# A change to a kernel

A Trainium2 kernel in raw Bass. Each change is traced through the code before it is run; then its result is given, and at the end why.

## The inputs

From the reference program:

~~~python
D_MODEL = 2048
BATCH = 1
SEQ = 256
DEPTH = 1
DEC_BATCH = 8
DEC_SEQ = 4
PAST_LEN = 256
PAGE_SIZE = 128
GDN_HEADS = 8
GDN_DK = 128
GDN_DV = 128
GDN_CONV = 4
GDN_CHUNK = 64
GDN_QK_W = GDN_HEADS * GDN_DK
GDN_V_W = GDN_HEADS * GDN_DV
DSA_HEADS = 8
DSA_KV_HEADS = 2
DSA_HEAD_DIM = 128
IDX_HEADS = 8
IDX_DIM = 64
IDX_SCALE = IDX_HEADS ** -0.5 * IDX_DIM ** -0.5
DSA_TOPK = 256
Q_BLOCK = 128
ROPE_THETA = 500000.0
ROPE_FRACTION = 4
D_FF = 5632
FFN_CONV = 3
NORM_EPS = 1e-6
kernel_name = "hybrid_gdn_dsa_convffn_decode_step"
~~~

The reference program's inputs, by name, type and shape:

~~~text
x_prompt: float32 [1, 256, 2048]
x_sample: float32 [8, 4, 2048]
c_prompt: float32 [1, 2048]
c_sample: float32 [8, 2048]
cache_k: float32 [1, 20, 128, 2, 128]
cache_v: float32 [1, 20, 128, 2, 128]
cache_idx_k: float32 [1, 20, 128, 64]
page_table: int32 [8, 2]
state_gdn: float32 [1, 8, 8, 128, 128]
state_gdn_conv: float32 [1, 8, 3, 3072]
state_ffn_conv: float32 [1, 8, 2, 11264]
w_ada: float32 [1, 2048, 12288]
b_ada: float32 [1, 12288]
g_norm1: float32 [1, 2048]
w_in: float32 [1, 2048, 10328]
w_gdn_conv: float32 [1, 4, 3072]
a_log: float32 [1, 8]
dt_bias: float32 [1, 8]
g_gdn_norm: float32 [1, 128]
w_gdn_out: float32 [1, 1024, 2048]
w_dsa_out: float32 [1, 1024, 2048]
w_o: float32 [1, 2048, 2048]
g_norm2: float32 [1, 2048]
w_up: float32 [1, 2048, 11264]
w_ffn_conv: float32 [1, 3, 11264]
b_ffn_conv: float32 [1, 11264]
w_down: float32 [1, 5632, 2048]
g_final: float32 [2048]
~~~

## The kernel

This version passes the check below. Parts that the changes do not touch are left out, as marked.

~~~python
from contextlib import ExitStack
import numpy as np
import concourse.bass as bass
from concourse import mybir
P = 128
D_MODEL, SEQ, DB, TS = 2048, 256, 8, 4
PAGE, PAST, NPOOL = 128, 256, 20
H, DK, CONV = 8, 128, 4
QH, KV, HD = 8, 2, 128
IH, ID = 8, 64
D_FF, FCONV = 5632, 3
ROPE_THETA, EPS = 500000.0, 1e-6
NS = DB * TS
N = SEQ + NS
NC = 1 + DB
NCP = NC + NC % 2
KT = D_MODEL // P
KS, CT = 4, 2
SLOT = KS * CT * P
RAW, RAW_A = 8, 4
RING, RING_A = 4, 2
QKV_T, Z_T, DSA_T = 3 * H, H, 16
FT = D_FF // P
FC = 4
NCH = FT // FC
HB = 4
LV = 7
# ... lines 28 to 32 left out
HI_F = (FCONV - 1) * DB
# ... lines 34 to 36 left out
V_GF = V_G2 + KT
V_WC = V_GF + KT
V_WF = V_WC + CONV * QKV_T
V_BF = V_WF + FCONV * 2 * FT
V_GN = V_BF + 2 * FT
V_ALL = V_GN + 1
PHASES = [("ada1", 2 * KT // CT * (KT // KS)), ("small", KT // KS), ("qkv", QKV_T // CT * (KT // KS)), ("z", Z_T // CT * (KT // KS)),
          ("dsa", DSA_T // CT * (KT // KS)), ("ada2", 4 * KT // CT * (KT // KS)),
          ("out", (KT // CT) * (2 * (KT // KS) + 2 * (H // KS))), ("wo", KT // CT * (KT // KS)),
          ("ffn", NCH * 2 * FC // CT * (KT // KS) + (NCH - 1) * KT // CT), ("last", KT // CT)]
BASE = {}
_b = 0
for _n, _c in PHASES:
# ... lines 50 to 55 stand in the diff
    c["ident"] = np.eye(P, dtype=f)
    c["ones"] = np.ones((P, P), f)
    j, i = np.meshgrid(np.arange(P), np.arange(P), indexing="ij")
    c["incl"] = (i >= j).astype(f)
    c["lev"] = np.stack([((i >> (l + 1)) == (j >> (l + 1))) & (((i >> l) & 1) == 1) & (((j >> l) & 1) == 0)
                         for l in range(LV)], 1).astype(f)
    js, is_ = np.meshgrid(np.arange(NS), np.arange(NS), indexing="ij")
    same = (js % DB) == (is_ % DB)
    tj, ti = js // DB, is_ // DB
    s = np.zeros((P, 4, NS), f)
# ... lines 66 to 77 left out
    for n, d in enumerate((HD, ID)):
        rot = d // 4
        half = rot // 2
# ... lines 81 to 108 left out
def decoder_step(nc, A, O):
    f32, f32r, i32 = mybir.dt.float32, mybir.dt.float32r, mybir.dt.int32
    ALU, ACT, AX = mybir.AluOpType, mybir.ActivationFunctionType, mybir.AxisListType
    ds = bass.ds
    ctx = ExitStack()
    with ctx:
        base0 = ((nc.sbuf_base + 31) // 32) * 32
        class Place:
            def __init__(self, at):
                self.at = at
            def take(self, name, shape, dt=f32):
                size = 4 * int(np.prod(shape[1:]))
                t = nc.alloc_sbuf_tensor_at(name, shape, dt, offset=self.at)
                self.at += (size + 31) // 32 * 32
                return t
# ... lines 124 to 137 left out
        vec = fixed.take("vec", [P, V_ALL])
        ada = fixed.take("ada", [P, 6 * KT, NC])
# ... lines 140 to 153 left out
        raw = [raw_a[:, r, :, :] for r in range(RAW_A)] + [raw_b[:, r, :, :] for r in range(RAW - RAW_A)]
# ... lines 155 to 157 left out
        pl = Place(rest_at)
# ... lines 159 to 202 left out
        gq = Place(tail_at)
# ... lines 204 to 241 left out
        dt_ = Place(tail_at)
# ... lines 243 to 261 left out
        assert du.at <= dsa_at + DSA_T * N * 4
        p_t = dt_.take("p_t", [P, 3, P])
        pn = dt_.take("pn", [NS, NS])
        pn_t = dt_.take("pn_t", [P, NS])
        o_n = dt_.take("o_n", [P, 2, P])
        o_ns = dt_.take("o_ns", [NS, P])
        rot_t = dt_.take("rot_t", [P, N])
        mp = Place(qkv_at + 2 * 4 * QH * N)
        mix = mp.take("mix_hi", [P, KT, N], f32r)
        mix_lo = mp.take("mix_lo", [P, KT, N], f32r)
# ... lines 272 to 287 stand in the diff
            return ctx.enter_context(nc.semaphore(name))
        raw_in = [sem(f"raw_in{i}") for i in range(RAW)]
        raw_free = [sem(f"raw_free{i}") for i in range(RAW)]
        hi_ready = sem("hi_ready")
        lo_ready, lo_dve = sem("lo_ready"), sem("lo_dve")
        ring_free = sem("ring_free")
        cond_cp = sem("cond_cp")
        cond_done = sem("cond_done")
        grp_free = [sem(f"grp_free{i}") for i in range(4)]
        c_in = sem("c_in")
        const_in, x_in, x_back, out_done = sem("const_in"), sem("x_in"), sem("x_back"), sem("out_done")
        c_ready = sem("c_ready")
        sq_ready, sq_used, ssq_ready, rs_ready = sem("sq_ready"), sem("sq_used"), sem("ssq_ready"), sem("rs_ready")
        h_t, h_hi_ready, h_lo_ready = sem("h_t"), sem("h_hi_ready"), sem("h_lo_ready")
        conv_y, conv_used = sem("conv_y"), sem("conv_used")
        small_done = sem("small_done")
        row_dve, row_act, row_tr = sem("row_dve"), sem("row_act"), sem("row_tr")
        G = {n: sem("gdn_" + n) for n in (
            "sq ssq rowm bc nrm br qk gram kt e d t1 t1t x xs dt t kss ra rt rs u us kend qkd sa S1 ks ssm rb sb o "
            "sin spout ssout dve").split()}
        X = {n: sem("dsa_" + n) for n in (
# ... lines 309 to 322 stand in the diff
        def grp(name, sets, g, i=0, per=0):
            return g % sets, gbase[name][g % sets] + g // sets + i * (per // sets)
        stretches, uses = [], [0] * RAW
        for first, end, size in ((0, BASE["ada2"], RAW), (BASE["ada2"], BASE["out"], RAW_A), (BASE["out"], NSLOTS, RAW)):
            stretches.append((first, end, size, list(uses)))
            for s_ in range(end - first):
                uses[s_ % size] += 1
        def raw_at(name, j, i=0, per=0):
            s_ = BASE[name] + j
            first, _, size, before = next(t for t in stretches if t[0] <= s_ < t[1])
            return (s_ - first) % size, before[(s_ - first) % size] + (s_ - first) // size + i * (per // size)
# ... lines 334 to 345 stand in the diff
            eng.wait_ge(raw_free[r], use + 2)
        GA, XA = 3, 1
        assert (GA * H + XA * QH) * CT == 4 * KT
        def split_at(name, j, i=0, per=0):
            s_ = BASE[name] + j
            return s_ % (RING_A if BASE["ada2"] <= s_ < BASE["out"] else RING), s_ + i * per
        LO_DVE = BASE["small"] // 2
        block = ctx.enter_context(nc.Block())
        @block.sync
        def _(sp):
            def load(r, use, slot):
# ... lines 357 to 362 stand in the diff
                    for r in range(size):
                        if r == RAW_A:
# ... lines 365 to 376 stand in the diff
                sp.dma_start(O["y"][:, k0 * N:k1 * N], x[:, k0:k1, :].rearrange("p k n -> p (k n)")).then_inc(out_done, 16)
            sp.wait_ge(out_done, 16 * (7 + 4))
            sp.wait_ge(G["spout"], 16 * (H + 1))
            sp.wait_ge(G["ssout"], 16 * (H + 1))
        @block.gpsimd
        def _(pool):
            for r in range(RAW):
                pool.sem_inc(raw_free[r], 1)
            pool.sem_inc(ring_free, RING)
            pool.sem_inc(sq_used, 2)
            pool.sem_inc(h_lo_ready, HB)
            def lo(name, j, i=0, per=0):
                r, _ = raw_at(name, j, i, per)
                q, cnt = split_at(name, j, i, per)
                pool.wait_ge(hi_ready, cnt + 1)
                nc.gpsimd.tensor_tensor(rest[r], raw[r], w_hi[q].bitcast(f32), ALU.subtract).then_inc(lo_ready, 1)
            def h_rest(base):
                with pool.Fori(0, KT // HB) as i:
                    for s_ in range(HB):
                        pool.wait_ge(h_hi_ready, i * HB + base + s_ + 1)
                        k = i * HB + s_
                        nc.gpsimd.tensor_tensor(h_lo[:, ds(k, 1), :].rearrange("p k n -> p (k n)"), hf[:, s_, :],
                                                h_hi[:, ds(k, 1), :].rearrange("p k n -> p (k n)").bitcast(f32),
                                                ALU.subtract).then_inc(h_lo_ready, 1)
# ... lines 401 to 405 left out
            nc.gpsimd.tensor_tensor(cact[:, :, 1, :], c_f[:, :, :], cact[:, :, 0, :].bitcast(f32), ALU.subtract).then_inc(c_ready, 1)
# ... lines 407 to 422 left out
        def _(act):
            A_ = nc.scalar.activation
            act.sem_inc(conv_used, 2)
            for g_ in range(4):
                act.sem_inc(grp_free[g_], 1)
            act.dma_start(c_f[:, :, :].rearrange("p k n -> p (k n)"), A["c"]).then_inc(c_in, 16)
            act.dma_start(consts[:, :], A["consts"]).then_inc(const_in, 16)
            act.dma_start(vec[:, :], A["vec"]).then_inc(const_in, 16)
            act.dma_start(heads_v[:, :], A["heads_v"]).then_inc(const_in, 16)
            act.dma_start(x[:, :, :].rearrange("p k n -> p (k n)"), A["x"]).then_inc(x_in, 16)
            act.dma_start(ptab[:, :], A["ptab"]).then_inc(X["load"], 16)
            def hi(name, j, i=0, per=0):
                r, use = raw_at(name, j, i, per)
                q, cnt = split_at(name, j, i, per)
                act.wait_ge(raw_in[r], use * 16 + 16)
                act.wait_ge(ring_free, cnt + 1 + (RING - RING_A if name == "ada2" else 0))
                A_(w_hi[q], raw[r], ACT.Copy).then_inc(hi_ready, 1)
# ... lines 440 to 442 left out
            A_(cact[:, :, 0, :], c_f[:, :, :], ACT.Copy).then_inc(c_ready, 1)
            def squares_of(n, i, s_, tile_done=None, before=0):
                if tile_done is not None:
                    act.wait_ge(tile_done, i * 2 + (before + s_ + 1))
                act.wait_ge(sq_used, i * 2 + n * KT + s_ + 1)
                A_(sq[:, s_, :], x[:, ds(i * 2 + s_, 1), :].rearrange("p k n -> p (k n)"),
                   ACT.Square).then_inc(sq_ready, 1)
            def rms(n):
# ... lines 451 to 455 left out
                A_(rsb[:, :], rsb[:, :], ACT.Exp, scale=-0.5).then_inc(rs_ready, 1)
            def h_round(base):
                with act.Fori(0, KT // HB) as i:
                    for s_ in range(HB):
                        act.wait_ge(h_t, i * HB + base + s_ + 1)
                        A_(h_hi[:, ds(i * HB + s_, 1), :].rearrange("p k n -> p (k n)"), hf[:, s_, :],
                           ACT.Copy).then_inc(h_hi_ready, 1)
# ... lines 463 to 468 left out
            act.wait_ge(const_in, 48)
# ... lines 470 to 474 left out
            act.dma_start(cst[:, :, 0:HI_S], A["gdn_hist"].rearrange("p (t n) -> p t n", t=QKV_T)).then_inc(const_in, 16)
            LA = 4
            def silu_tiles(g, i=0, per=0):
                for c in range(CT):
                    n = g * CT + c
                    t = i * (per * CT) + n
                    act.wait_ge(conv_y, t + 1)
# ... lines 482 to 508 left out
            def z_tiles(g, i=0, per=0):
                bs, _ = grp("z", 2, g)
# ... lines 511 to 540 left out
            def norms(n, m):
# ... lines 542 to 549 left out
                for c in range(3):
                    last = A_(br[:, c, :], bank[4 + c][:, 0:N], ACT.Copy)
# ... lines 552 to 555 left out
            with act.Fori(0, H) as h:
# ... lines 557 to 561 left out
                for l in range(1, LV):
# ... lines 563 to 565 left out
                    A_(x_p[:, :, :].rearrange("p c n -> p (c n)"), bank[4][:, 0:2 * P], ACT.Copy).then_inc(G["xs"], 1)
                    hi("ada2", l + 2, h, 4 * GA)
                for c in range(2):
# ... lines 569 to 571 left out
                    A_(r_p[:, :], bank[6][:, 0:P], ACT.Copy).then_inc(G["rs"], 1)
# ... lines 573 to 575 left out
                    A_(u_p[:, :], bank[6][:, 0:P], ACT.Copy).then_inc(G["us"], 1)
                    hi("ada2", LV + 2 + c, h, 4 * GA)
                act.wait_ge(G["o"], h + 1)
                act.dma_start(O["state_p"][ds(h, 1), :, :].rearrange("h p n -> (h p) n"), st_p[:, :]).then_inc(G["spout"], 16)
# ... lines 580 to 592 left out
            def gather(b, g):
                pid = act.value_load(ptab[0:1, 2 * b + g:2 * b + g + 1], min_val=0, max_val=NPOOL - 1)
                u = ID * (b % 2)
                act.dma_start(ik_c[u:u + ID, b // 2, PAGE * g:PAGE * (g + 1)],
                              A["cik"][ds(pid, 1), :, :].rearrange("s p n -> (s p) n")).then_inc(X["load"], 16)
                act.dma_start(kt_c[:, b, :, PAGE * g:PAGE * (g + 1)],
                              A["ck"][ds(pid, 1), :, :].rearrange("s p (k n) -> (s p) k n", k=KV)).then_inc(X["load"], 16)
                act.dma_start(v_c[:, b, g, :],
                              A["cv"][ds(pid, 1), :, :].rearrange("s p n -> (s p) n")).then_inc(X["load"], 16)
# ... lines 602 to 604 left out
            act.dma_start(O["k"], dsa[:, QH:QH + KV, :].rearrange("p k n -> p (k n)")).then_inc(out_done, 16)
            act.dma_start(O["v"], dsa[:, QH + KV:QH + 2 * KV, :].rearrange("p k n -> p (k n)")).then_inc(out_done, 16)
            act.dma_start(O["ik"], ikk[0:ID, :]).then_inc(out_done, 16)
# ... lines 608 to 612 left out
            A_(vtok_s[0:NS, :], bank[5][0:NS, 0:KV * HD], ACT.Copy).then_inc(X["vtd"], 1)
            for n in range(3 * IH):
                act.wait_ge(X["idx"], n + 1)
# ... lines 616 to 624 left out
            def sparse_head(h, last):
                j0 = 4 * GA * H
# ... lines 627 to 634 left out
                A_(p_t[:, :, :].rearrange("p c n -> p (c n)"), bank[5][:, 0:3 * P], ACT.Copy).then_inc(X["pts"], 1)
# ... lines 636 to 641 left out
            def gate_tiles(which, i, g0):
                bs, _ = grp("out", 4, 4 * g0 + which)
                wait_group(act, "out", 4 * g0 + which, i, 8)
                act.wait_ge(mix_done, i * 2 + g0 + 1)
                for c in range(CT):
                    last = A_(sg[:, which, c, :], bank[2 * bs + c][:, 0:N], ACT.Sigmoid)
                last.then_inc(g_sig, 1)
                act.wait_ge(g_sig, (i * 2 + g0) * 2 + which + 1)
                act.sem_inc(grp_free[bs], 1)
            act.wait_ge(out_done, 16 * 5)
            act.wait_ge(X["end"], QH)
            for j in range(LA):
                hi("out", j)
            def out_body(i, hold=0):
                for g0 in range(2):
                    for j in range(4):
                        hi("out", LA + 12 * g0 + j, i, 24)
                    gate_tiles(0, i, g0)
                    for j in range(4, 8):
                        hi("out", LA + 12 * g0 + j, i, 24)
                    gate_tiles(1, i, g0)
                    for j in range(8, 12):
                        hi("out", LA + 12 * g0 + j, i, 24)
            with act.Fori(0, 4) as i:
                out_body(i)
# ... lines 667 to 672 stand in the diff
                    for s_ in range(2):
                        squares_of(1, (j - 11) // 4, s_, x_done)
            for g in range(6, KT // 2):
                for s_ in range(2):
                    squares_of(1, g, s_, x_done)
# ... lines 678 to 718 stand in the diff
            V = nc.vector
            T_, S_, STT, CP = V.tensor_tensor, V.tensor_scalar, V.scalar_tensor_tensor, V.tensor_copy
            row = lambda a: a.rearrange("p k n -> p (k n)")
            def cond_copy(name, g, sets, i=0, per=0):
                wait_group(dve, name, g, i, per)
                CP(cond_t[:, :], bank[2 * (g % sets)][0:2 * NCP, 0:CT * P]).then_inc(cond_cp, 1)
            def cond_bias(name, g, sets, i=0, per=0):
                n0 = g + (2 * KT // CT if name == "ada2" else 0)
                dve.wait_ge(cond_done, i * per + (n0 + 1))
                t = i * (per * CT) + n0 * CT
                T_(ada[:, ds(t, CT), :], bank[2 * (g % sets) + 1][:, 0:CT * NCP].rearrange("p (c n) -> p c n", c=CT)[:, :, 0:NC],
                   vec[:, ds(t + V_BADA, CT)].unsqueeze(2).to_broadcast([P, CT, NC]), ALU.add).then_inc(grp_free[g % sets], 1)
            dve.sem_inc(mix_done, 1)
            def ada1_pair(first, i=0):
                for g in (first, first + 1):
                    for j in (4 * g + 1, 4 * g + 3):
                        r, _ = raw_at("ada1", j, i, 8)
                        q, n = split_at("ada1", j, i, 8)
                        dve.wait_ge(hi_ready, n + 1)
                        T_(rest[r], raw[r], w_hi[q].bitcast(f32), ALU.subtract).then_inc(lo_dve, 1)
# ... lines 739 to 741 left out
                    if g == 0:
                        dve.wait_ge(const_in, 48)
# ... lines 744 to 751 left out
            def scale_shift(n, sub):
# ... lines 753 to 757 left out
                with dve.Fori(0, KT // HB) as i:
# ... lines 759 to 770 left out
                    for s_ in range(HB):
                        k = i * HB + s_
                        sh = row(ada[:, ds(k + 3 * sub * KT, 1), :])
                        T_(hf[:, s_, SEQ:].rearrange("p (t b) -> p t b", b=DB), ht[:, s_, SEQ:].rearrange("p (t b) -> p t b", b=DB),
                           sh[:, 1:NC].unsqueeze(1).to_broadcast([P, TS, DB]), ALU.add).then_inc(h_t, 1)
# ... lines 776 to 779 left out
            dve.wait_ge(const_in, 64)
            def conv(psum, c, src, y, st, tile, tap0, taps, hist, ntile, keep):
                CP(src[:, c, taps - 1:taps - 1 + SEQ], psum[:, 0:SEQ])
                CP(row(st[:, ds(tile, 1), hist:hist + NS]), psum[:, SEQ:N])
                dve.drain()
                for w_ in range(taps):
                    wc = vec[:, ds(tile + (tap0 + w_ * ntile), 1)]
                    sp_ = src[:, c, w_:w_ + SEQ]
                    ss_ = row(st[:, ds(tile, 1), DB * w_:DB * w_ + NS])
                    if w_ == 0:
                        S_(y[:, c, 0:SEQ], sp_, wc, None, ALU.mult)
                        S_(y[:, c, SEQ:], ss_, wc, None, ALU.mult)
                        CP(row(keep[:, ds(tile, 1), :]), src[:, c, SEQ:SEQ + taps - 1])
                    else:
                        STT(y[:, c, 0:SEQ], sp_, wc, y[:, c, 0:SEQ], ALU.mult, ALU.add)
                        last = STT(y[:, c, SEQ:], ss_, wc, y[:, c, SEQ:], ALU.mult, ALU.add)
                    if w_ < taps - 1:
                        dve.drain()
                return last
            bs, _ = grp("small", 1, 0)
# ... lines 800 to 805 left out
            dve.sem_inc(grp_free[bs], 1)
            dve.sem_inc(small_done, 1)
            with dve.Fori(0, 6) as i:
                for g in range(2):
                    bs, _ = grp("qkv", 2, g)
                    wait_group(dve, "qkv", g, i, 2)
                    for c in range(CT):
                        t = i * 4 + 2 * g + c
                        dve.wait_ge(conv_used, t + 1)
                        conv(bank[2 * bs + c], c, cin, cy, cst, t, V_WC, CONV, HI_S, QKV_T, cpt).then_inc(conv_y, 1)
                    dve.drain()
                    dve.sem_inc(grp_free[bs], 1)
# ... lines 818 to 838 left out
            with dve.Fori(0, 4) as i:
                for g in range(2):
                    bs, _ = grp("dsa", 2, g)
                    wait_group(dve, "dsa", g, i, 2)
                    for c in range(CT):
                        last = CP(row(dsa[:, ds(i * 4 + 2 * g + c, 1), :]), bank[2 * bs + c][:, 0:N])
# ... lines 845 to 861 left out
            with dve.Fori(0, H) as h:
# ... lines 863 to 899 left out
                for l in range(1, LV):
# ... lines 901 to 928 left out
                    w_ = 4 if l < LV - 1 else 2
# ... lines 930 to 998 left out
            def accumulate(n):
                dve.wait_ge(X["rel"], n + 1)
                h_ = n % IH
                if n < 2 * IH:
                    out_, in_, w_ = sc_p[:, n // IH, :], rel[:, n % 2, 0:SEQ], iw_t[:, n // IH, h_:h_ + 1]
                else:
                    out_, in_, w_ = sc_s[:, :], rel[0:NS, n % 2, :], iw_s[:, h_:h_ + 1]
# ... lines 1006 to 1011 left out
            sets = [(sc_p[:, 0, :], wk_p[:, 0, :], top8[:, 0, :]), (sc_p[:, 1, :], wk_p[:, 1, :], top8[:, 1, :]),
# ... lines 1013 to 1041 left out
            s_, w_, t8 = sets[2]
# ... lines 1043 to 1072 left out
            with dve.Fori(0, QH) as h:
# ... lines 1074 to 1112 left out
                dve.sem_inc(X["end"], 1)
            dve.wait_ge(out_done, 16 * 5)
            with dve.Fori(0, 4) as i:
                for g0 in range(2):
                    for which in range(2):
                        bs, _ = grp("out", 4, 4 * g0 + 2 + which)
# ... lines 1119 to 1122 left out
                        dve.drain()
                        dve.sem_inc(grp_free[bs], 1)
                    for c in range(CT):
                        T_(mt[:, c, :], mt[:, c, :], sg[:, 1, c, :], ALU.add)
                    dve.drain()
                    for c in range(CT):
                        CP(row(mix[:, ds(i * 4 + 2 * g0 + c, 1), :]), mt[:, c, :])
                    dve.drain()
                    for c in range(CT):
                        k = i * 4 + 2 * g0 + c
# ... lines 1133 to 1206 stand in the diff
                    k = i * 2 + s_
                    xt = row(x[:, ds(k, 1), :])
                    last = STT(xt, xt, vec[:, ds(k + V_GF, 1)], rsb[:, :], ALU.mult, ALU.mult)
                dve.drain()
                dve.sem_inc(y_ready, 1)
        @block.tensor
        def _(pe):
            MM = nc.tensor.matmul
            row = lambda a: a.rearrange("p k n -> p (k n)")
            def tr(out, in_, n):
                return nc.tensor.transpose(out, in_, ident[0:n, 0:n])
            def wait_rest(name, j, i, per):
                _, cnt = split_at(name, j, i, per)
# ... lines 1220 to 1225 left out
            def cond(name, g, sets, s_, i=0, per=0):
                j = 4 * g + s_
                if s_ == 0:
                    n0 = g + (2 * KT // CT if name == "ada2" else 0)
                    pe.wait_ge(cond_cp, i * per + (n0 + 3 - sets))
                r, _ = raw_at(name, j, i, 4 * per)
# ... lines 1232 to 1238 left out
                for k in range(KS):
                    last = MM(out[0:NCP, 0:CT * P], cact[:, s_ * KS + k, 0, :], rest[r][:, k, :],
                              start=False, stop=(s_ * KS + k == KT - 1))
                    if k == 0:
                        last.then_inc(ring_free, 1)
                last.then_inc(raw_free[r], 1)
            def turn(name, g, sets, i=0, per=0):
                n0 = g + (2 * KT // CT if name == "ada2" else 0)
                bs, cnt = grp(name, sets, g, i, per)
                pe.wait_ge(cond_cp, i * per + (n0 + 3))
                pe.wait_ge(grp_free[bs], cnt + 1)
                for c in range(CT):
                    last = MM(bank[2 * bs + 1][:, c * NCP:(c + 1) * NCP], cond_t[:, c * P:(c + 1) * P],
                              cv["fold"][0:2 * NCP, :], start=True, stop=True)
                last.then_inc(cond_done, 1)
            def slot(name, j, hi_of, lo_of, banks, first, last_, i=0, per=0):
                r, _ = raw_at(name, j, i, per)
                q, cnt = split_at(name, j, i, per)
                pe.wait_ge(hi_ready, cnt + 1)
                for k in range(KS):
                    for c in range(CT):
                        w_ = w_hi[q][:, k, c * P:(c + 1) * P]
                        MM(banks[c][:, 0:N], w_, hi_of(k), start=(first and k == 0), stop=False)
                        ins = MM(banks[c][:, 0:N], w_, lo_of(k), start=False, stop=False)
                wait_rest(name, j, i, per)
                for k in range(KS):
                    for c in range(CT):
                        ins = MM(banks[c][:, 0:N], rest[r][:, k, c * P:(c + 1) * P], hi_of(k),
                                 start=False, stop=(last_ and k == KS - 1))
# ... lines 1268 to 1274 stand in the diff
                for s_ in range(nslots):
# ... lines 1276 to 1281 stand in the diff
            def norm_part(n, s_, i=0):
                pe.wait_ge(sq_ready, 2 * i + (n * KT + s_ + 1))
                MM(bank[7][:, 0:N], ones, sq[:, s_ % 2, :], start=(s_ == 0), stop=(s_ == KT - 1)).then_inc(sq_used, 1)
            def norm_end(n):
                pe.wait_ge(sq_used, (n + 1) * KT + 2)
                pe.sem_inc(ssq_ready, 1)
            pe.wait_ge(c_ready, 2)
            def ada1_pair(first, i=0):
                for g in (first, first + 1):
                    for s_ in range(KT // KS):
# ... lines 1292 to 1294 left out
                    if g == 0:
                        pe.wait_ge(const_in, 48)
# ... lines 1297 to 1314 left out
            for g in (DSA_T // CT - 2, DSA_T // CT - 1):
                bs, cnt = grp("dsa", 2, g)
                pe.wait_ge(grp_free[bs], cnt + 2)
            for m, bk in ((0, 2), (3, 3)):
                for c in range(3):
                    w_ = P if c < 2 else NS
# ... lines 1321 to 1423 left out
            for c in range(3):
                w_ = P if c < 2 else NS
# ... lines 1426 to 1428 left out
            for n in range(3 * IH):
# ... lines 1430 to 1441 left out
                ins.then_inc(X["idx"], 1)
            pe.wait_ge(X["rel"], 3 * IH)
            MM(bank[2][:, 0:N], rotm[:, 0, :], dsa[:, 0, :], start=True, stop=True).then_inc(X["rotq"], 1)
            with pe.Fori(0, QH) as h:
# ... lines 1446 to 1455 left out
                MM(bank[2][:, 0:N], rotm[:, 0, :], row(dsa[:, ds((h + 1) & (QH - 1), 1), :]), start=True, stop=True).then_inc(X["rotq"], 1)
# ... lines 1457 to 1484 left out
            pe.wait_ge(X["end"], QH)
            oh, ol = (lambda k: og_hi[:, k, :]), (lambda k: og_lo[:, k, :])
            dh, dl = (lambda k: do_hi[:, k, :]), (lambda k: do_lo[:, k, :])
            with pe.Fori(0, 4) as i:
                for g0 in range(2):
                    j = 12 * g0
                    group("out", 4, 4 * g0, j, 4, hh, hl, i, 8, 24)
                    group("out", 4, 4 * g0 + 1, j + 4, 4, hh, hl, i, 8, 24)
                    group("out", 4, 4 * g0 + 2, j + 8, 2, oh, ol, i, 8, 24)
                    group("out", 4, 4 * g0 + 3, j + 10, 2, dh, dl, i, 8, 24)
            pe.wait_ge(mix_done, KT // CT + 1)
            mh, ml = (lambda k: mix[:, k, :]), (lambda k: mix_lo[:, k, :])
            for g in range(KT // CT):
                group("wo", 3, g, 4 * g, 4, mh, ml)
                for s_ in range(CT * g - CT, CT * g):
                    if s_ >= 0:
                        norm_part(1, s_)
# ... lines 1502 to 1527 stand in the diff
def slots_of(w, tiles):
    k, c = w.shape
    a = w.reshape(k // (KS * P), KS, P, c // (CT * P), CT * P)
    return a.transpose(3, 0, 2, 1, 4).reshape(c // (CT * P), k // (KS * P), P, SLOT)
def feature_major(a):
    t, f = a.shape
    return np.ascontiguousarray(a.reshape(t, f // P, P).transpose(2, 1, 0))
def columns(v):
    return v.reshape(-1, P).T
def kernel(**inputs):
    import concourse.bacc as bacc
    from concourse.bass_utils import run_bass_kernel_spmd
    I = {k: np.asarray(v) for k, v in inputs.items()}
# ... lines 1541 to 1548 left out
    half = 2 * KT // CT
# ... lines 1550 to 1556 left out
    up, dn = slots_of(I["w_up"][0], None), slots_of(I["w_down"][0], None)
# ... lines 1558 to 1563 left out
    stream = np.concatenate([parts[n] for n, _ in PHASES])
# ... lines 1565 to 1567 left out
    A = {
# ... lines 1569 to 1619 left out
~~~

## The check

Each version is built for the chip and then run in the instruction-level simulator with its race detector on. The run must end, and the outputs must be finite and agree with the reference within bounds. A version can fail by a data race, a semaphore race, a deadlock, NaN or inf, wrong values, a read of memory that it has not written, or a refusal by the build. The simulator fills memory that was never written with NaN and refuses most reads of bytes that still belong to an earlier tile.

## Change 1, to the kernel above

~~~diff
--- before.py
+++ after.py
@@ -50,6 +50,26 @@
     BASE[_n] = _b
     _b += _c
 NSLOTS = _b
+SUPERS = ((0, 4), (4, 4), (8, 3))
+_b = BASE["ffn"]
+for _n, (_c, _k) in enumerate(SUPERS):
+    BASE[f"up{_n}"] = _b
+    _b += _k * 2 * FC // CT * (KT // KS)
+    BASE[f"dn{_n}"] = _b
+    _b += _k * (KT // CT)
+assert _b == NSLOTS
+def ffn_slots():
+    per, up_of = 4 * (KT // KS) + KT // CT, (0, KT // KS, 2 * (KT // KS) + KT // CT, 3 * (KT // KS) + KT // CT)
+    out = []
+    for first, count in SUPERS:
+        for c in range(first, first + count):
+            for q in range(4):
+                at = BASE["ffn"] + (q * (KT // KS) if c == 0 else per * c - KT // CT + up_of[q])
+                out += [at + k for k in range(KT // KS)]
+        for m in range(KT // CT):
+            for c in range(first, first + count):
+                out.append(BASE["last"] + m if c == NCH - 1 else BASE["ffn"] + per * c + 3 * KT // CT + m)
+    return out
 def constants():
     f = np.float32
     c = {}
@@ -272,16 +292,16 @@
         sg = mp.take("sg", [P, 2, CT, N])
         mt = mp.take("mt", [P, CT, N])
         fp = Place(np_.at)
-        act_f = fp.take("act_f", [P, CT, N])
-        act_hi = fp.take("act_hi", [P, 2, FC, N], f32r)
-        act_lo = fp.take("act_lo", [P, 2, FC, N], f32r)
-        fst = fp.take("fst", [P, 2 * FT, HI_F + NS])
+        act_hi = fp.take("act_hi", [P, 4 * FC, N], f32r)
+        act_lo = fp.take("act_lo", [P, 4 * FC, N], f32r)
+        y_g = fp.take("y_g", [P, CT, N])
+        y_v = fp.take("y_v", [P, CT, N])
+        ftl = fp.take("ftl", [P, 2 * FT, HI_F])
         fpt = fp.take("fpt", [P, 2 * FT, FCONV - 1])
-        fin = fp.take("fin", [P, CT, FCONV - 1 + SEQ])
-        fy = fp.take("fy", [P, CT, N])
-        fsil = fp.take("fsil", [P, CT, N])
-        dtmp = fp.take("dtmp", [P, NS])
-        for q_ in (pl, gq, dt_, mp, fp):
+        fh = Place(max(fp.at, mp.at))
+        hcx = fh.take("hcx", [P, 2 * FT, NS])
+        htmp = fh.take("htmp", [P, 2 * FT, DB])
+        for q_ in (pl, gq, dt_, mp, fp, fh):
             assert q_.at <= nc.sbuf_usable_end, (q_.at, nc.sbuf_usable_end)
         bank = [ctx.enter_context(nc.psum_tensor(f"bank{i}", [P, 512], f32)) for i in range(8)]
         def sem(name):
@@ -309,14 +329,16 @@
             "load rot rotd clr sw vt vtd idx rel acc newk topk q rotq s m p pn pt ptm pts o on ot end outd ikn").split()}
         g_sig, mix_done = sem("g_sig"), sem("mix_done")
         x_done = sem("x_done")
-        sil_done, act_ready, down_done = sem("sil_done"), sem("act_ready"), sem("down_done")
+        tap_done, tap_used, y_done, sil_done = sem("tap_done"), sem("tap_used"), sem("y_done"), sem("sil_done")
+        act_done, act_hi_done, act_ready, down_done = sem("act_done"), sem("act_hi_done"), sem("act_ready"), sem("down_done")
+        hist_in, hist_z = sem("hist_in"), sem("hist_z")
         y_ready = sem("y_ready")
         used = [0] * 4
         gbase = {}
         for name, groups, sets in (("ada1", 2 * KT // CT, 2), ("small", 1, 1), ("qkv", QKV_T // CT, 2), ("z", Z_T // CT, 2),
                                    ("dsa", DSA_T // CT, 2), ("ada2", 4 * KT // CT, 1),
                                    ("out", 4 * (KT // CT), 4), ("wo", KT // CT, 3),
-                                   ("ffn", NCH * 2 * FC // CT + (NCH - 1) * KT // CT, 4), ("last", KT // CT, 3)):
+                                   ("up0", 16, 2), ("dn0", 8, 2), ("up1", 16, 2), ("dn1", 8, 2), ("up2", 12, 2), ("dn2", 8, 2)):
             gbase[name] = list(used)
             for s_ in range(sets):
                 used[s_] += (groups - s_ + sets - 1) // sets
@@ -334,12 +356,9 @@
         def wait_group(eng, name, g, i=0, per=0):
             if name == "out":
                 j, per_j = 12 * (g // 4) + (3, 7, 9, 11)[g % 4], 3 * per
-            elif name == "ffn":
-                n, m = divmod(g - 4, 12)
-                j = 4 * g + 3 if g < 4 else 16 + 24 * n + (3, 7, 8, 9, 10, 11, 12, 13, 14, 15, 19, 23)[m]
-                per_j = 2 * per
-            elif name == "last":
-                j, per_j = g, per
+            elif name[:2] == "dn":
+                k = SUPERS[int(name[2])][1]
+                j, per_j = k * g + k - 1, k * per
             else:
                 j, per_j = 4 * g + 3, 4 * per
             r, use = raw_at(name, j, i, per_j)
@@ -357,6 +376,9 @@
                 sp.wait_ge(raw_free[r], use + 1)
                 sp.dma_start(raw[r].rearrange("p k c -> p (k c)"),
                              A["stream"][ds(slot, 1), :, :].rearrange("s p n -> (s p) n")).then_inc(raw_in[r], 16)
+            def load_one(r, use, at):
+                sp.wait_ge(raw_free[r], use + 1)
+                sp.dma_start(raw[r].rearrange("p k c -> p (k c)"), A["stream"][at, :, :]).then_inc(raw_in[r], 16)
             for n, (first, end, size, before) in enumerate(stretches):
                 peel = 0
                 if n == 2:
@@ -365,12 +387,16 @@
                             sp.wait_ge(X["end"], QH)
                         load(r, before[r], first + r)
                     peel = 1
+                    end = BASE["ffn"]
                 loops = (end - first) // size
                 with sp.Fori(peel, loops) as i:
                     for r in range(size):
                         load(r, i + before[r], i * size + (first + r))
                 for r in range(end - first - loops * size):
                     load(r, before[r] + loops, first + loops * size + r)
+            for j, at in enumerate(ffn_slots()):
+                r, use = raw_at("ffn", j)
+                load_one(r, use, at)
             for part in range(4):
                 k0, k1 = part * KT // 4, (part + 1) * KT // 4
                 sp.wait_ge(y_ready, k1 // 2)
@@ -667,6 +693,8 @@
             bs, _ = grp("out", 4, 4 * (KT // CT) - 1)
             wait_group(act, "out", 4 * (KT // CT) - 1)
             act.dma_start(x[:, :, :].rearrange("p k n -> p (k n)"), A["x"]).then_inc(x_back, 16)
+            act.wait_ge(hist_z, 1)
+            act.dma_start(hcx[:, :, 0:HI_F], A["ffn_hist"].rearrange("p (t n) -> p t n", t=2 * FT)).then_inc(hist_in, 16)
             for j in range(LA, 32):
                 hi("wo", j)
                 if j >= 11 and j % 4 == 3:
@@ -678,41 +706,62 @@
             rms(1)
             for j in range(LA):
                 hi("ffn", j)
-            act.dma_start(fst[:, :, 0:HI_F], A["ffn_hist"].rearrange("p (t n) -> p t n", t=2 * FT)).then_inc(const_in, 16)
             h_round(KT)
-            def ffn_silu(c0, i):
-                for c in range(CT):
-                    t = i * FC + c0 + c
-                    act.wait_ge(conv_y, QKV_T + i * FC + c0 + c + 1)
-                    A_(fsil[:, c, :], fy[:, c, :], ACT.Silu,
-                       bias=vec[:, ds(t + V_BF, 1)]).then_inc(sil_done, 1)
-            for j in range(4):
-                hi("ffn", LA + j)
-            ffn_silu(0, 0)
-            for j in range(4, 12):
-                hi("ffn", LA + j)
-            ffn_silu(2, 0)
-            for j in range(12, 16):
-                hi("ffn", LA + j)
-            with act.Fori(0, NCH - 1) as i:
-                for j in range(4):
-                    hi("ffn", 16 + LA + j, i, 24)
-                ffn_silu(0, i + 1)
-                for j in range(4, 20):
-                    hi("ffn", 16 + LA + j, i, 24)
-                ffn_silu(2, i + 1)
-                for j in range(20, 24):
-                    hi("ffn", 16 + LA + j, i, 24)
-            for j in range(LA, KT // CT):
-                hi("last", j)
-                if j >= 5:
-                    for s_ in range(2):
-                        squares_of(2, j - 5, s_, down_done, (NCH - 1) * KT)
-            for g in range(3, KT // 2):
-                for s_ in range(2):
-                    squares_of(2, g, s_, down_done, (NCH - 1) * KT)
-            act.dma_start(O["ffn_tail_s"].rearrange("p (t n) -> p t n", t=2 * FT), fst[:, :, NS:]).then_inc(out_done, 16)
+            AC = ACT.Copy
+            def taps(name, g, y, t, i=0, per=0):
+                bs, _ = grp(name, 2, g)
+                wait_group(act, name, g, i, per)
+                for c in range(CT):
+                    A_(y[:, c, 0:SEQ], bank[2 * bs + c][:, 0:SEQ], AC, scale=vec[:, ds(t + (c + V_WF + (FCONV - 1) * 2 * FT), 1)])
+                for c in range(CT):
+                    A_(fpt[:, ds(t + c, 1), :].rearrange("p k n -> p (k n)"), bank[2 * bs + c][:, SEQ - FCONV + 1:SEQ], AC)
+                    last = A_(ftl[:, ds(t + c, 1), :].rearrange("p k n -> p (k n)"), bank[2 * bs + c][:, N - HI_F:N], AC)
+                last.then_inc(tap_done, 1)
+            def silu_pair(p, t):
+                act.wait_ge(y_done, p + 1)
+                act.wait_ge(act_done, p + 1)
+                for c in range(CT):
+                    last = A_(bank[4 + c][:, 0:N], y_g[:, c, :], ACT.Silu, bias=vec[:, ds(t + (c + V_BF), 1)])
+                last.then_inc(sil_done, 1)
+            def act_round(p, at):
+                act.wait_ge(act_done, p + 2)
+                for c in range(CT):
+                    last = A_(act_hi[:, ds(at + c, 1), :].rearrange("p k n -> p (k n)"), bank[6 + c][:, 0:N], AC)
+                last.then_inc(act_hi_done, 1)
+            for j in range(LA, 8):
+                hi("ffn", j)
+            for n, (first, count) in enumerate(SUPERS):
+                up = f"up{n}"
+                with act.Fori(0, count) as i:
+                    for half in range(2):
+                        g, j = 2 * half, 8 + 8 * half
+                        p, t = i * 2 + (2 * first + half), i * FC + (FC * first + CT * half)
+                        taps(up, g, y_g, t, i, 4)
+                        hi(up, j, i, 16)
+                        hi(up, j + 1, i, 16)
+                        silu_pair(p, t)
+                        hi(up, j + 2, i, 16)
+                        hi(up, j + 3, i, 16)
+                        taps(up, g + 1, y_v, t + FT, i, 4)
+                        hi(up, j + 4, i, 16)
+                        hi(up, j + 5, i, 16)
+                        act_round(p, i * FC + CT * half)
+                        hi(up, j + 6, i, 16)
+                        hi(up, j + 7, i, 16)
+                if n < len(SUPERS) - 1:
+                    with act.Fori(0, count) as i:
+                        for j in range(8, 16):
+                            hi(f"dn{n}", j, i, 8)
+            act.wait_ge(tap_done, 4 * NCH)
+            act.dma_start(O["ffn_tail_s"], ftl[:, :, :].rearrange("p t n -> p (t n)")).then_inc(out_done, 16)
             act.dma_start(O["ffn_tail_p"], fpt[:, :, :].rearrange("p t n -> p (t n)")).then_inc(out_done, 16)
+            k = SUPERS[-1][1]
+            for m in range(KT // CT):
+                for j in range(8 if m == 0 else 7 + k * m, min(7 + k * m + k, k * KT // CT)):
+                    hi("dn2", j)
+                act.wait_ge(down_done, (len(SUPERS) - 1) * (KT // CT) + m + 1)
+                for s_ in range(CT):
+                    squares_of(2, m, s_)
             rms(2)
         @block.vector
         def _(dve):
@@ -1133,74 +1182,90 @@
                         T_(row(mix_lo[:, ds(k, 1), :]), mt[:, c, :], row(mix[:, ds(k, 1), :]).bitcast(f32), ALU.subtract)
                     dve.drain()
                     dve.sem_inc(mix_done, 1)
-            def residual(psum, t, gate_tile, tmp):
-                xt, gt = row(x[:, ds(t, 1), :]), row(ada[:, ds(gate_tile, 1), :])
-                STT(xt[:, 0:SEQ], psum[:, 0:SEQ], gt[:, 0:1], xt[:, 0:SEQ], ALU.mult, ALU.add)
-                T_(tmp.rearrange("p (t b) -> p t b", b=DB), psum[:, SEQ:N].rearrange("p (t b) -> p t b", b=DB),
-                   gt[:, 1:NC].unsqueeze(1).to_broadcast([P, TS, DB]), ALU.mult)
-                dve.drain()
-                return T_(xt[:, SEQ:], xt[:, SEQ:], tmp, ALU.add)
+            V.memset(hcx[:, :, HI_F:], 0.0)
+            dve.drain()
+            dve.sem_inc(hist_z, 1)
+            def residual(bs, t, gate_tile):
+                tb = lambda a: a.rearrange("p (t b) -> p t b", b=DB)
+                for c in range(CT):
+                    xt, gt = row(x[:, ds(t + c, 1), :]), row(ada[:, ds(gate_tile + (t + c), 1), :])
+                    STT(xt[:, 0:SEQ], bank[2 * bs + c][:, 0:SEQ], gt[:, 0:1], xt[:, 0:SEQ], ALU.mult, ALU.add)
+                for c in range(CT):
+                    gt, ps = row(ada[:, ds(gate_tile + (t + c), 1), :]), bank[2 * bs + c][:, SEQ:N]
+                    T_(tb(ps), tb(ps), gt[:, 1:NC].unsqueeze(1).to_broadcast([P, TS, DB]), ALU.mult)
+                dve.drain()
+                for c in range(CT):
+                    xt = row(x[:, ds(t + c, 1), :])
+                    T_(xt[:, SEQ:], xt[:, SEQ:], bank[2 * bs + c][:, SEQ:N], ALU.add)
+                dve.drain()
             dve.wait_ge(x_back, 16)
+            dve.wait_ge(hist_in, 16)
+            h_old, h_new = hcx[:, :, 0:DB], hcx[:, :, DB:HI_F]
+            wf = lambda w_: vec[:, V_WF + w_ * 2 * FT:V_WF + (w_ + 1) * 2 * FT].unsqueeze(2).to_broadcast([P, 2 * FT, DB])
+            T_(htmp[:, :, :], h_new, wf(1), ALU.mult)
+            T_(h_old, h_old, wf(0), ALU.mult)
+            dve.drain()
+            T_(h_new, h_new, wf(0), ALU.mult)
+            T_(h_old, h_old, htmp[:, :, :], ALU.add)
             for g in range(KT // CT):
                 bs, _ = grp("wo", 3, g)
                 wait_group(dve, "wo", g)
-                for c in range(CT):
-                    t = 2 * g + c
-                    residual(bank[2 * bs + c], t, t + 2 * KT, mt[:, c, 0:NS]).then_inc(x_done, 1)
-                dve.drain()
+                residual(bs, 2 * g, 2 * KT)
                 dve.sem_inc(grp_free[bs], 1)
+                dve.sem_inc(x_done, 2)
+            dve.sem_inc(act_done, 1)
+            dve.sem_inc(sil_done, 1)
+            dve.sem_inc(act_hi_done, 1)
             scale_shift(1, 1)
             dve.drain()
-            V.memset(fin[:, :, 0:FCONV - 1], 0.0)
-            dve.wait_ge(const_in, 80)
-            def ffn_gate(g, idx, half, i, per):
-                bs, _ = grp("ffn", 4, g)
-                wait_group(dve, "ffn", g, idx, per)
-                for c in range(CT):
-                    t = i * FC + 2 * half + c
-                    conv(bank[2 * bs + c], c, fin, fy, fst, t, V_WF, FCONV, HI_F, 2 * FT, fpt)
-                    dve.drain()
-                    dve.sem_inc(conv_y, 1)
+            def taps(name, g, y, t, n_tap, i, per):
+                bs, _ = grp(name, 2, g)
+                ps = lambda c: bank[2 * bs + c]
+                w_of = lambda c, w_: vec[:, ds(t + (c + V_WF + w_ * 2 * FT), 1)]
+                wait_group(dve, name, g, i, per)
+                dve.wait_ge(tap_done, n_tap)
+                for c in range(CT):
+                    STT(y[:, c, SEQ:], ps(c)[:, SEQ:N], w_of(c, 2), row(hcx[:, ds(t + c, 1), :]), ALU.mult, ALU.add)
+                for c in range(CT):
+                    STT(y[:, c, 1:SEQ], ps(c)[:, 0:SEQ - 1], w_of(c, 1), y[:, c, 1:SEQ], ALU.mult, ALU.add)
+                dve.drain()
+                for c in range(CT):
+                    STT(y[:, c, SEQ + DB:], ps(c)[:, SEQ:N - DB], w_of(c, 1), y[:, c, SEQ + DB:], ALU.mult, ALU.add)
+                for c in range(CT):
+                    STT(y[:, c, 2:SEQ], ps(c)[:, 0:SEQ - 2], w_of(c, 0), y[:, c, 2:SEQ], ALU.mult, ALU.add)
+                dve.drain()
+                for c in range(CT):
+                    STT(y[:, c, SEQ + 2 * DB:], ps(c)[:, SEQ:N - 2 * DB], w_of(c, 0), y[:, c, SEQ + 2 * DB:], ALU.mult, ALU.add)
+                dve.drain()
                 dve.sem_inc(grp_free[bs], 1)
-            def ffn_val(g, idx, half, i, per):
-                bs, _ = grp("ffn", 4, g)
-                wait_group(dve, "ffn", g, idx, per)
-                for c in range(CT):
-                    t = i * FC + 2 * half + c
-                    dve.wait_ge(sil_done, t + 1)
-                    conv(bank[2 * bs + c], c, fin, fy, fst, t + FT, V_WF, FCONV, HI_F, 2 * FT, fpt)
-                    dve.drain()
-                    STT(act_f[:, c, :], fy[:, c, :], vec[:, ds(t + FT + V_BF, 1)], fsil[:, c, :], ALU.add, ALU.mult)
-                dve.drain()
-                dve.sem_inc(grp_free[bs], 1)
-                dst = (i & 1) * FC + 2 * half
-                ah = act_hi[:, :, :, :].rearrange("p a c n -> p (a c) n")[:, ds(dst, CT), :]
-                al = act_lo[:, :, :, :].rearrange("p a c n -> p (a c) n")[:, ds(dst, CT), :]
-                CP(ah, act_f[:, :, :])
-                dve.drain()
-                T_(al, act_f[:, :, :], ah.bitcast(f32), ALU.subtract)
+            def up_pair(name, half, first, i):
+                p, t = i * 2 + (2 * first + half), i * FC + (FC * first + CT * half)
+                at = i * FC + CT * half
+                dve.wait_ge(sil_done, p + 1)
+                taps(name, 2 * half, y_g, t, p * 2 + 1, i, 4)
+                dve.sem_inc(y_done, 1)
+                taps(name, 2 * half + 1, y_v, t + FT, p * 2 + 2, i, 4)
+                dve.wait_ge(sil_done, p + 2)
+                dve.wait_ge(act_hi_done, p + 1)
+                for c in range(CT):
+                    last = STT(bank[6 + c][:, 0:N], y_v[:, c, :], vec[:, ds(t + (c + FT + V_BF), 1)], bank[4 + c][:, 0:N], ALU.add, ALU.mult)
+                dve.drain()
+                dve.sem_inc(act_done, 1)
+                dve.wait_ge(act_hi_done, p + 2)
+                for c in range(CT):
+                    T_(row(act_lo[:, ds(at + c, 1), :]), bank[6 + c][:, 0:N], row(act_hi[:, ds(at + c, 1), :]).bitcast(f32), ALU.subtract)
                 dve.drain()
                 dve.sem_inc(act_ready, 1)
-            def ffn_down(name, sets, g, idx, per):
+            for n, (first, count) in enumerate(SUPERS):
+                with dve.Fori(0, count) as i:
+                    for half in range(2):
+                        up_pair(f"up{n}", half, first, i)
                 for m in range(KT // CT):
-                    bs, _ = grp(name, sets, g + m)
-                    wait_group(dve, name, g + m, idx, per)
-                    for c in range(CT):
-                        residual(bank[2 * bs + c], 2 * m + c, 2 * m + c + 5 * KT, dtmp[:, :])
-                        dve.drain()
-                        dve.sem_inc(down_done, 1)
+                    bs, _ = grp(f"dn{n}", 2, m)
+                    wait_group(dve, f"dn{n}", m)
+                    residual(bs, 2 * m, 5 * KT)
                     dve.sem_inc(grp_free[bs], 1)
-            ffn_gate(0, 0, 0, 0, 0)
-            ffn_val(1, 0, 0, 0, 0)
-            ffn_gate(2, 0, 1, 0, 0)
-            ffn_val(3, 0, 1, 0, 0)
-            with dve.Fori(0, NCH - 1) as i:
-                ffn_gate(4, i, 0, i + 1, 12)
-                ffn_val(5, i, 0, i + 1, 12)
-                ffn_down("ffn", 4, 6, i, 12)
-                ffn_gate(14, i, 1, i + 1, 12)
-                ffn_val(15, i, 1, i + 1, 12)
-            ffn_down("last", 3, 0, 0, 0)
+                    dve.sem_inc(down_done, 1)
             dve.wait_ge(rs_ready, 3)
             with dve.Fori(0, KT // 2) as i:
                 for s_ in range(2):
@@ -1268,7 +1333,7 @@
                         if k == 0 and c == 0:
                             ins.then_inc(ring_free, 1)
                 ins.then_inc(raw_free[r], 1)
-            def group(name, sets, g, j0, nslots, hi_t, lo_t, i=0, per_g=0, per_j=0, norm=None):
+            def group(name, sets, g, j0, nslots, hi_t, lo_t, i=0, per_g=0, per_j=0, norm=None, chunk=None):
                 bs, cnt = grp(name, sets, g, i, per_g)
                 banks = (bank[2 * bs], bank[2 * bs + 1])
                 pe.wait_ge(grp_free[bs], cnt + 1)
@@ -1276,6 +1341,8 @@
                     if norm is not None:
                         pe.wait_ge(h_lo_ready, norm * KT + HB + (s_ + 1) * KS)
                         pe.wait_ge(h_hi_ready, norm * KT + (s_ + 1) * KS)
+                    if chunk is not None:
+                        pe.wait_ge(act_ready, 2 * (chunk + s_) + 2)
                     slot(name, j0 + s_, lambda k: hi_t(s_ * KS + k), lambda k: lo_t(s_ * KS + k), banks,
                          s_ == 0, s_ == nslots - 1, i, per_j)
             hh, hl = (lambda k: h_hi[:, k, :]), (lambda k: h_lo[:, k, :])
@@ -1502,26 +1569,26 @@
             for s_ in range(KT - CT, KT):
                 norm_part(1, s_)
             norm_end(1)
-            def down(name, sets, g, j, chunk, i, per_g, per_j):
-                pe.wait_ge(act_ready, chunk * 2 + 2)
-                par = (chunk & 1) * FC
-                ah = act_hi[:, :, :, :].rearrange("p a c n -> p (a c) n")
-                al = act_lo[:, :, :, :].rearrange("p a c n -> p (a c) n")
-                for m in range(KT // CT):
-                    group(name, sets, g + m, j + m, 1, lambda k: row(ah[:, ds(par + k, 1), :]), lambda k: row(al[:, ds(par + k, 1), :]),
-                          i, per_g, per_j)
-                    for s_ in range(CT * m - 2 * CT, CT * m - CT):
-                        if name == "last" and s_ >= 0:
-                            norm_part(2, s_)
-            for g in range(4):
-                group("ffn", 4, g, 4 * g, 4, hh, hl, norm=None if g else 1)
-            with pe.Fori(0, NCH - 1) as i:
-                group("ffn", 4, 4, 16, 4, hh, hl, i, 12, 24)
-                group("ffn", 4, 5, 20, 4, hh, hl, i, 12, 24)
-                down("ffn", 4, 6, 24, i, i, 12, 24)
-                group("ffn", 4, 14, 32, 4, hh, hl, i, 12, 24)
-                group("ffn", 4, 15, 36, 4, hh, hl, i, 12, 24)
-            down("last", 3, 0, 0, NCH - 1, 0, 0, 0)
+            ah, al = (lambda k: act_hi[:, k, :]), (lambda k: act_lo[:, k, :])
+            for n, (first, count) in enumerate(SUPERS):
+                up, dn = f"up{n}", f"dn{n}"
+                if n == 0:
+                    for g in range(4):
+                        group(up, 2, g, 4 * g, 4, hh, hl, norm=None if g else 1)
+                peel = 1 if n == 0 else 0
+                with pe.Fori(0, count - peel) as i:
+                    for g in range(4):
+                        group(up, 2, g + 4 * peel, 4 * g + 16 * peel, 4, hh, hl, i, 4, 16)
+                if n < len(SUPERS) - 1:
+                    with pe.Fori(0, KT // CT // 2) as i:
+                        for m in range(2):
+                            group(dn, 2, m, count * m, count, ah, al, i, 2, 2 * count, chunk=first)
+                else:
+                    for m in range(KT // CT):
+                        group(dn, 2, m, count * m, count, ah, al, chunk=first)
+                        for s_ in range(CT * m - 2 * CT, CT * m - CT):
+                            if s_ >= 0:
+                                norm_part(2, s_)
             for s_ in range(KT - 2 * CT, KT):
                 norm_part(2, s_)
             norm_end(2)
~~~

### Trace

1. Hunks in order.
   - `SUPERS`, new BASE keys and `ffn_slots()` reorder the stream.
   - The buffers become `act_hi/act_lo [P,16,N]`, `y_g`, `y_v`, `ftl`, `fpt`, `hcx`, `htmp`.
   - New semaphores are added, and `gbase` gets up/dn entries with 2 sets. `wait_group` gets a dn branch.
   - SP ends its stretch at `BASE["ffn"]`, then calls `load_one` per slot.
   - ACT loads the history early and gains `taps`, `silu_pair`, `act_round`.
   - DVE gets a memset of `hcx`, a new `residual`, the history products, `taps` and `up_pair`.
   - PE gets `chunk` waits and the new group order. Banks 0-3 accumulate, banks 4-5 hold silu, banks 6-7 hold the product, and bank 7 also takes norms.

2. Slot counts. KT=16, KS=4, CT=2, NCH=11. Old ffn is 11*4*4+10*8=256, and last is 8, giving 264. New: up0 4*16=64, dn0 32, up1 64, dn1 32, up2 48, dn2 24, total 264. The assert holds.

3. `ffn_slots`. per=16+8=24 and `up_of`=(0,4,16,20). Old PE order: chunk 0 at 0..15. For iteration i, groups sit at 16+24i and 20+24i, down at 24+24i..31+24i, groups at 32+24i and 36+24i. For c=i+1, per*c-8 = 24i+16, so offsets 0,4,16,20 match. Down of chunk c=i is at 24+24c, and 3*KT//CT=24. Both match; chunk 10 uses last+m. The dn order is m outer, chunk inner, as PE consumes `count*m+s_`.

4. SP. Stretch 3 starts at BASE["out"] with RAW=8. Its length to ffn is out 8*(8+4)=96 plus wo 32, so 128, a multiple of 8. Loops run 1..15 with no remainder. `raw_at("ffn", j)` gives (128+j)%8 with use before+16+j//8. This matches the PE numbering.

5. `raw_at` with names. `raw_at("up0", j, i, 16)` adds i*2 uses, correct. dn0 with PE per_j 2*count=8 adds 1. In `wait_group("dn0", g)`, per=0 and j=4g+3. dn1 base is 64+32+64=160, aligned. up2 base is 192, aligned mod 8. dn2 base is 240, aligned. For dn2, k=3 and j=3g+2, per 0: fine. The last slot frees the raw slot through the `raw_free` increment, count use+2, attached to the last matmul.

6. `split_at`: cnt is s_+i*per and q is s_%4 outside ada2. For up with per 16, q is fixed. dn with per 8 is fixed too.

7. ACT hi order. It issues ffn 0..7 before super 0. Per iteration it issues 8..23 relative, so up0 ends at 64+8=72, which is dn0 slot 8. The dn0 loop is `count`=4 times hi 8..15 with per 8, giving dn0 8..39. dn0 has 32, so this reaches up1 slot 7. up1 iterations then issue 8..23, ending at up1 slot 71, or dn1 7. dn1 is the same. up2 has 3 iterations, up to 48+8, so dn2 0..7. dn2, m=0: range(8, min(10,24)) is 8,9. m=1: range(10,13). m=5: 22,23 through min(25,24). m=6: range(25,24) is empty. All 24 are covered once.

8. Can ACT block on `ring_free`? hi(slot s) waits for PE to have begun the low part of slot s-4, since `ring_free` is cnt+1 with RING initial. In up0 i=0, taps g=0 waits for group 0 (slots 0-3). Slots 0-7 are already issued, and hi 4..7 need PE at slots 0..3. Then hi 8,9 need slots 4,5, whose `grp_free` set 1 is available after wo. `silu_pair(p)` waits for `y_done` from DVE taps. DVE needs `sil_done` and `tap_done`, available. hi 10,11 follow. taps g=1 waits for slots 4-7: issued. hi 12,13 need PE at slots 8,9, which is group 2 on set 0. That waits for DVE to free set 0, done before `y_done`. `act_round` waits for `act_done` p+2, from DVE after taps on y_v. hi 14,15 need slots 10,11. The cycle is open.

9. Lookahead into dn. At the last up0 iteration, half=1, ACT issues j=16..23, which is dn0 slots 0..7. dn0 slot s_=3 waits for `act_ready` >= 2*3+2=8, from the final pair. hi for dn0 4 needs `ring_free` of dn0 slot 0, whose chunk wait is `act_ready`>=2. Is anything after pair 7's `act_round` required first? In half=1, j=8+8=16. taps g=2, hi 16,17 (dn0 0,1), silu, hi 18,19, taps g=3, hi 20,21 (dn0 4,5), `act_round`, hi 22,23 (dn0 6,7). hi 20 needs dn0 slot 0 and hi 21 needs slot 1. Those need `grp_free` set 0, freed by DVE taps of g=2, done before `y_done`. They also need `act_ready` 2 and 4, done. `act_round` then follows, and hi 22 and 23 need slots 2 (act_ready 6) and 3 (act_ready 8). Slot 3 needs DVE after `act_hi_done`, already given. For up2, count 3: hi 20,21 sit at dn2 slots 4,5 and need slots 0,1 with chunk 8, 9: `act_ready` 18, 20. hi 22 needs slot 2 (chunk 10): `act_ready` 22, after `act_round`. hi 23 needs dn2 slot 3, which is group 1 and set 1, freed by DVE taps y_v. No cycle.

10. Lo halves. GpSimd produces `rest` for ffn. The diff changes no pool code, although the names "ffn" and "last" may appear in lines 407 to 422, left out. `raw_at("ffn", …)` still works there. An old loop written over i with per 24 and then "last" gives the same consecutive sequence, because 264 slots from BASE["ffn"] are contiguous and both 24 and 8 are multiples of 8. Those lines are unseen.

11. `grp` values with 2 sets. Old wo used 3 sets: set 0 has 3 groups, set 1 has 3, set 2 has 2. up0 `gbase` counts continue per set. PE per_g=4 gives i*2 uses, right. dn0 PE per_g=2, i*1, right. PE waits for `grp_free`[bs] cnt+1, and DVE increments once per group. Peel: `group(up,2,g+4,4g+16,…)`, count-1=3 iterations, right.

12. Banks 4,5 during wo. Set 2 is banks 4,5, used by wo groups 2 and 5. ACT writes bank 4 in `silu_pair` after `y_done` and `act_done` p+1. DVE's first `act_done` follows its wo residuals, so the banks are drained. Bank 7 holds norm 1; rms(1) on ACT reads it earlier, and DVE writes bank 6,7 only after `scale_shift`, which needs rs_ready.

13. Bank 7 and norm 2. PE runs `norm_part(2, s_)` in dn2, waiting for `sq_ready`. ACT squares only after `down_done` 17, later than DVE's final reads of banks 6 and 7 on the same queue, with drains. Ordered. Norm lag: PE at m=2 needs squares of m=0. ACT issues those after `down_done`, with hi up to slot 9 already issued. PE at group 2 needs slots 6..8, fine. At m=3 after group 3 (slots 9..11), hi 10-12 come in ACT's m=1, which waits for hi 12's ring at slot 8. PE reaches slot 8, then `norm_part(2,0)`, whose squares precede. Good.

14. `squares_of(2, m, s_)`: i=m as Python int, ds(2m+s_), wait m*2+32+s_+1, `sq_used` initial 2. s_ picks the sq buffer. Matches PE.

15. Collisions in banks 0-3: ACT taps read, then DVE waits for `tap_done`. `tap_done` is attached to the last copy, and ACT is strict FIFO; the passing kernel's `last.then_inc` on banked copies has the same form, and completion in queue order follows from one pipeline. DVE taps follow: `y[:, c, 1:SEQ]` accumulates onto ACT's scale output. First column: tap 2 only, right for zero prompt history.

16. Taps arithmetic for samples. Token t, time-major DB: y = w2*x_t + hcx. `hcx[0:8]` = w0*h0 + w1*h1, `hcx[8:16]` = w0*h1, rest 0. HI_F=16, NS=32. In the history code, `htmp`=h_new*w1 and h_old*=w0, drain, then h_new*=w0 and h_old+=htmp. No dve.drain follows the last two, but waits, residual drains and `scale_shift` separate them from first use. Shifts: y[SEQ+8:] += w1*ps[SEQ:N-8], y[SEQ+16:] += w0*ps[SEQ:N-16]. Correct. Tail: last 16 columns, N-HI_F; `fst[:, :, NS:]` was columns 32..47 of history+32, the last 16 of the new tokens. Same.

17. Is y_g reuse safe? ACT taps(p+1) overwrites y_g after `silu_pair(p)`, its own read, and knows that read complete: `act_round(p)` before it waits for `act_done` p+2, which DVE raises only after its wait for `sil_done` p+2. DVE's writes to y_g precede `y_done`, already awaited. y_v: ACT taps for p+1 write y_v while DVE's product of p may read it? ACT passed `act_round(p)`, waiting for `act_done` p+2, after the product. y_g: DVE waits for `sil_done` p+1 as well. Closed.

18. `act_hi` WAR against PE. In super 1, ACT writes `act_hi[0:2]` while PE may still be reading it in dn0. `act_round(p=8)` waits for `act_done` 10, which DVE reaches only after all dn0 residuals, which wait for PE groups through `raw_free`. Closed. Super 2 likewise.

19. DVE `T_(tb(ps), tb(ps), gt...)` writes PSUM in fp32 with one PSUM input: legal. The product STT has one PSUM input (bank 4) and y_v in SBUF. The `act_lo` subtraction takes bank 6 and SBUF. Each is legal. DVE on bank 2*bs meets no other engine: PE waits on `grp_free`, and ACT's `wait_group("out",…)` users are earlier.

20. Placement. `hcx` starts at max(fp.at, mp.at), so it clears `mix`, `sg`, `mt`. It is memset by DVE after the final out iteration. Are those bytes used by earlier phases, such as SP-side caches or PE operands `og`, `do`, `h_hi` read in out? The region lies above `mp` and `fp`; `np_` sits in unseen lines. If `og_hi` or `do_hi` lived above `mp.at`, DVE's `mix_done` would not order PE's reads, but DVE waits every out group, whose matmuls are those readers. `hcx` history DMA is behind `hist_z`. Columns 0:16 and 16: are disjoint anyway. ACT waits `hist_z` before hi wo 4: DVE reaches it without wo. Fine.

21. `act_hi`, `y_g`, `ftl` begin at `np_.at` and may overlap `mix`, `mix_lo` (PE reads in wo), `sg`, `mt`. First writes: ACT taps after wo; norm 1 ends after the last wo group, and `h_round` needs it. Closed. `residual` no longer uses `mt`.

22. Size. `hcx` is 88*32*4=11264 and `htmp` 88*8*4=2816. `fp`: act 2*16*288*4=36864, y 4608, ftl 5632, fpt 704, total 47808; the old one had 18432+2304+16896+704+2064+4608+128=45136. The growth over `mp` cannot be totalled from the printed lines, and the assert guards it.

23. Final counts. `out_done` remains 2 tails, 7 in total. The old `const_in` 80 wait vanishes with its DMA; `hist_in` replaces it. ACT reads `act_done` p+1: DVE seeds 1, so p=0 needs 1 and p needs the product of p-1. `sil_done` seeds 1, p+1 then p+2. Two incrementers on one semaphore: DVE's seed and ACT's increments. Could ACT's come before the seed? ACT waits `y_done`, which follows. `act_hi_done` is the same. `x_done` grows by 2 per group, and squares wait up to 16. Fine.

24. The ffn_tail DMA `wait_ge(tap_done, 4*NCH)`=44 with 22 pairs times 2 = 44. All satisfied.

25. No fault was found. The riskiest access is DVE's PSUM product in banks 6 and 7 against norm squares in bank 7, closed by `act.wait_ge(down_done, …)`. Unseen GpSimd lo lines and the space total remain. The forecast is a pass.

Verdict before the run: it passes the check (chance of passing: 77 in 100).

### Result

The version passed the check. It also gave the right result on a Trainium2 chip.

## Why change 1 passed

A near version failed with a data race:

~~~text
PsumBankConflict: PSUM bank conflict (core 0): DVE READ(bank0) and the earlier Activation READ(bank0) both use PSUM bank 0, partitions 0-31, and nothing orders them: the earlier instruction is Activation instruction #928 and engine DVE is only synchronized with Activation instructions through #923.
Prior Instruction I-2869 : ACT Activation out=[dt.float32@y_g_158_set:[[576, 128], [1, 256]]] in=[dt.float32@bank0_set:[[512, 128], [1, 256]], 0, dt.float32@vec_50_set:R[Activation_tmp_2867][[593, 128], [1, 1]], 0] func=ActivationFunctionType.Copy 
[cut]
~~~

From that version to this one:

~~~diff
--- before.py
+++ after.py
@@ -758,5 +758,5 @@
             k = SUPERS[-1][1]
             for m in range(KT // CT):
-                for j in range(8 + k * m, min(8 + k * m + k, k * KT // CT)):
+                for j in range(8 if m == 0 else 7 + k * m, min(7 + k * m + k, k * KT // CT)):
                     hi("dn2", j)
                 act.wait_ge(down_done, (len(SUPERS) - 1) * (KT // CT) + m + 1)
@@ -1224,7 +1224,7 @@
                 w_of = lambda c, w_: vec[:, ds(t + (c + V_WF + w_ * 2 * FT), 1)]
                 wait_group(dve, name, g, i, per)
+                dve.wait_ge(tap_done, n_tap)
                 for c in range(CT):
                     STT(y[:, c, SEQ:], ps(c)[:, SEQ:N], w_of(c, 2), row(hcx[:, ds(t + c, 1), :]), ALU.mult, ALU.add)
-                dve.wait_ge(tap_done, n_tap)
                 for c in range(CT):
                     STT(y[:, c, 1:SEQ], ps(c)[:, 0:SEQ - 1], w_of(c, 1), y[:, c, 1:SEQ], ALU.mult, ALU.add)
@@ -1587,8 +1587,8 @@
                     for m in range(KT // CT):
                         group(dn, 2, m, count * m, count, ah, al, chunk=first)
-                        for s_ in range(CT * m - CT, CT * m):
+                        for s_ in range(CT * m - 2 * CT, CT * m - CT):
                             if s_ >= 0:
                                 norm_part(2, s_)
-            for s_ in range(KT - CT, KT):
+            for s_ in range(KT - 2 * CT, KT):
                 norm_part(2, s_)
             norm_end(2)
~~~

The tightest spot is the new sharing of one accumulator bank by two readers. ACT's `taps` reads `bank[2 * bs + c]` three ways (scaled copy to `y`, `fpt`, `ftl`), and DVE's `taps` reads the same bank. `wait_group` orders each engine only behind PE, so both may start together.

The line that keeps them apart is `dve.wait_ge(tap_done, n_tap)`, standing before the first `STT`. ACT's last copy carries `.then_inc(tap_done, 1)`, and `n_tap` is `p * 2 + 1` for the gate and `p * 2 + 2` for the value.

The near version had that wait after the first loop of `STT`. That loop writes only `y[:, c, SEQ:]`, which ACT does not write, so SBUF looked safe, but it reads `ps(c)[:, SEQ:N]` from the bank ACT is still reading. The message names that pair: a DVE read of bank0 against ACT's `y_g` copy, I-2869, with DVE synchronized only through Activation #923 and the copy at #928.

The deciding rule is stated by the message and by the Trainium skill's PSUM page: two engines on one bank and quadrant collide, read against read included, even at disjoint columns. On the chip, by that page, it raises an error and can return wrong data; no chip run of the near version is shown.

The other hunks of the repair do not touch this pair of reads. They break a circular wait in `dn2`: in the near version ACT issued `hi("dn2", 10)` before the squares of group 0. That `hi` needs PE at slot 6 in group 2, while PE waited for those squares after group 1. The message does not report this wait.

The trace in hindsight. The forecast was right. Step 15 decided it: "ACT taps read, then DVE waits for `tap_done`" is the order the near version lacked, though the step did not say that two reads alone collide. Step 19's sentence that DVE on bank `2 * bs` meets no other engine holds only for the banks `residual` reads; in `taps`, ACT reads the same banks, as step 15 says. Step 25 names banks 6 and 7 as the riskiest access, but the near version failed on bank 0, in `taps`. Step 15 also rested on a guess about completion within ACT's queue. Step 10 rested on the left-out GpSimd lines, and steps 20 and 22 on unseen placement. The passing build and run settle the space total and show no fault from the left-out lines.

To carry over. When a change lets a second engine read a PSUM bank that another engine also reads, check that the cross-engine wait stands before the first access to the bank, not merely before the first shared SBUF bytes.
